# A change to a kernel

A Trainium2 kernel in Tile. Each change is traced through the code before it is run; then its result is given, and at the end why.

## The inputs

From the reference program:

~~~python
D_MODEL = 1024
BATCH = 1
SEQ = 1024
DEPTH = 1
POOL_WINDOWS = (2, 4, 8, 16)
POOL_WIDTH = D_MODEL // 2
POOL_GROUP = POOL_WIDTH // len(POOL_WINDOWS)
N_HEADS = 8
QK_NOPE = 64
QK_ROPE = 32
QK_HEAD = QK_NOPE + QK_ROPE
V_HEAD = 64
ATTN_WIDTH = N_HEADS * V_HEAD
Q_LORA = D_MODEL // 4
KV_LORA = D_MODEL // 8
MIX_WIDTH = POOL_WIDTH + ATTN_WIDTH
IN_SPLITS = (POOL_WIDTH, POOL_WIDTH, Q_LORA, KV_LORA, QK_ROPE, ATTN_WIDTH)
IN_WIDTH = sum(IN_SPLITS)
ROPE_THETA = 10000.0
Q_BLOCK = 128
EPS = 1e-6
kernel_name = "hybrid_pool_mla_adaln_encoder_layer"
_drawn_inputs = setup_inputs
def setup_inputs(seed: int = 0) -> dict:
    key = jax.random.key(seed)
    ks = jax.random.split(key, 20)
    L, D = DEPTH, D_MODEL
    nrm = lambda k, shape, fan: jax.random.normal(k, shape, jnp.float32) * fan ** -0.5
    gain = lambda k, shape: 1.0 + 0.05 * jax.random.normal(k, shape, jnp.float32)
    return {
        "x": jax.random.normal(ks[0], (BATCH, SEQ, D), jnp.float32),
        "c": jax.random.normal(ks[1], (BATCH, D), jnp.float32),
        "positions": jnp.tile(jnp.arange(SEQ, dtype=jnp.int32)[None, :], (BATCH, 1)),
        "ada_w": nrm(ks[2], (L, D, 3 * D), D) * 0.5,
        "ada_b": 0.02 * jax.random.normal(ks[3], (L, 3 * D), jnp.float32),
        "norm_g": gain(ks[4], (L, D)),
        "w_in": nrm(ks[5], (L, D, IN_WIDTH), D),
        "pool_w": nrm(ks[6], (L, len(POOL_WINDOWS), POOL_GROUP, POOL_GROUP), POOL_GROUP),
        "pool_scale": gain(ks[7], (L, POOL_WIDTH)),
        "g_q_lat": gain(ks[8], (L, Q_LORA)),
        "w_uq": nrm(ks[9], (L, Q_LORA, N_HEADS * QK_HEAD), Q_LORA),
        "g_kv_lat": gain(ks[10], (L, KV_LORA)),
        "w_ukv": nrm(ks[11], (L, KV_LORA, N_HEADS * (QK_NOPE + V_HEAD)), KV_LORA),
        "g_qnorm": gain(ks[12], (L, QK_HEAD)),
        "g_knorm": gain(ks[13], (L, QK_HEAD)),
        "w_out": nrm(ks[14], (L, MIX_WIDTH, D), MIX_WIDTH),
    }
def setup_inputs(seed=0):
    import zlib
    import numpy as np
    out = dict(_drawn_inputs(seed))
    spreads = {}
    factors = {'ada_b': 5.407,
     'norm_g': 5.913,
     'pool_scale': 8.0,
     'g_q_lat': 8.0,
     'w_uq': 4.902,
     'g_kv_lat': 8.0,
     'g_qnorm': 8.0,
     'g_knorm': 8.0}
    for name, (base, spread) in spreads.items():
        noise = np.random.default_rng([zlib.crc32(name.encode()), seed]).standard_normal(out[name].shape)
        drawn = base * np.exp(spread * noise) if base else spread * noise
        out[name] = __import__('jax').numpy.asarray(drawn.astype(out[name].dtype))
    for name, factor in factors.items():
        out[name] = (out[name] * factor).astype(out[name].dtype)
    return out
~~~

## The kernel

This version passes the check below. Parts that the changes do not touch are left out, as marked.

~~~python
from contextlib import ExitStack
import concourse.bass as bass
import concourse.tile as tile
from concourse import mybir
from concourse._compat import with_exitstack
from concourse.masks import make_identity
F32 = mybir.dt.float32
F32R = mybir.dt.float32r
F16 = mybir.dt.float16
I32 = mybir.dt.int32
AF = mybir.ActivationFunctionType
ALU = mybir.AluOpType
AX = mybir.AxisListType
PSUM = bass.MemoryType.PSUM
P = 128
S = 1024
D = 1024
NK = 8
H = 8
LAT = 416
HD = 96
HW = 97
VW = 130
EPS = 1e-6
WINDOWS = (2, 4, 8, 16)
MAGIC = 12582912.0
TWO_PI_PARTS = (6.28125, 0.001934051513671875, 1.255422830581665e-06, 2.430839973754928e-10)
INV_2PI = 0.15915494309189535
GC = 384
XH = 6
XS = (0, 1)
YX = (1, 2)
SMK = 0
SQ = 512
TBK = 4
YS = (8, 9, 10, 11, 12, 13)
NF = 6
LAG = 6
RR = (1,)
RS = 4
ONE = ()
GTG = ("xl5", "xh6", "xl6", "xh7")
RT = ("xh4", "xl4", "xh5", "xh1")
LN2 = 0.6931471805599453
SM_AB, SM_NG, SM_GL, SM_PS, SM_INV, SM_EDGE, SM_N = 0, 24, 32, 35, 39, 55, 119
@with_exitstack
def body(ctx, tc, small, cond, xT, ada_sc, ada_sh, ada_gt, w_lat, w_fm, pool_w, w_uq, w_ukv, gains, pos, w_out, out):
    nc = tc.nc
    V, A, G, T, SY = nc.vector, nc.scalar, nc.gpsimd, nc.tensor, nc.sync
    def f32(ap):
        return ap.bitcast(F32)
    cp = ctx.enter_context(tc.tile_pool(name="const", bufs=1))
    wp = ctx.enter_context(tc.tile_pool(name="wring", bufs=2))
    xp = ctx.enter_context(tc.tile_pool(name="xsplit", bufs=1))
    def const(shape, name, dt=F32):
        return cp.tile(shape, dt, tag=name, name=name)
# ... lines 57 to 69 left out
    ebias = const([P, 1], "ebias")
    V.memset(ebias, 6.0 * LN2)
    ab1 = const([P, NK], "ab1")
    a_col = const([P, NK], "a_col")
# ... lines 74 to 80 left out
    esc = const([P, 1], "esc")
    nesc = const([P, 1], "nesc")
    xh = [xp.tile([P, S], F32R, tag=f"xh{k}", name=f"xh{k}") for k in range(NK)]
    xl = [xp.tile([P, S], F32R, tag=f"xl{k}", name=f"xl{k}") for k in range(NK)]
    def mod_col(dst, w, cb):
        V.scalar_tensor_tensor(w, w, 1.0, cb, ALU.mult, ALU.mult, accum_out=dst)
    def rsqrt0(y, v):
        V.tensor_scalar(y.bitcast(I32), v.bitcast(I32), 1, None, ALU.logical_shift_right)
        V.tensor_scalar(y.bitcast(I32), y.bitcast(I32), -1.0, 1597463007.0, ALU.mult, ALU.add)
    def rsqrt_(tmp, dst, ssq, n, d):
        v, t = tmp[:, 0, :n], tmp[:, 1, :n]
        V.tensor_scalar(v, ssq, 1.0 / d, EPS, ALU.mult, ALU.add)
        rsqrt0(dst, v)
        for _ in range(3):
            V.tensor_tensor(t, dst, dst, ALU.mult)
            V.scalar_tensor_tensor(t, t, -0.5, v, ALU.mult, ALU.mult)
            V.scalar_tensor_tensor(dst, t, 1.5, dst, ALU.add, ALU.mult)
    pre = ctx.enter_context(ExitStack())
    bank = pre.enter_context(tc.tile_pool(name="psB", bufs=7, space=PSUM))
    smallp = pre.enter_context(tc.tile_pool(name="psC", bufs=1, space=PSUM))
    def bk(name):
        return bank.tile([P, 512], F32, tag="b", name=name)
    def sbk(name):
        return smallp.tile([P, 512], F32, tag="sm", name=name)
    fm_ps = {}
    def fm_weights(i):
        raw = wp.tile([P, NK, P], F32, tag="raw", name=f"fraw{i}")
        SY.dma_start(raw, w_fm[i])
        hi = wp.tile([P, NK, P], F32R, tag="whi", name=f"whi{i}")
        lo = wp.tile([P, NK, P], F32R, tag="wlo", name=f"wlo{i}")
        for k in range(NK):
            ak = a_col[:, k:k + 1]
            A.activation(hi[:, k, :], raw[:, k, :], AF.Copy, scale=ak)
            V.scalar_tensor_tensor(lo[:, k, :], raw[:, k, :], ak, f32(hi[:, k, :]), ALU.mult, ALU.subtract)
        return raw, hi, lo
    def fm_bias(i, pb):
        G.tensor_tensor(pb, pb, shift.unsqueeze(2).broadcast_to([P, NK, P]), ALU.mult)
        for n in (4, 2, 1):
            G.tensor_tensor(pb[:, :n], pb[:, :n], pb[:, n:2 * n], ALU.add)
        psb = sbk(f"psb{i}")
        T.matmul(psb[:, 0:1], pb[:, 0, :], ones[:, 0:1], start=True, stop=True)
        V.tensor_copy(bias_fm[:, i:i + 1], psb[:, 0:1])
    def fm_mm(i, hi, lo, k0=0, k1=NK):
        if k0 == 0:
            fm_ps[i] = [bk(f"fps{i}_{n}") for n in range(2)]
        ps = fm_ps[i]
        for k in range(k0, k1):
            for j, (w, x_) in enumerate(((hi, xh), (hi, xl), (lo, xh))):
                for n in range(2):
                    T.matmul(ps[n], w[:, k, :], x_[k][:, n * 512:(n + 1) * 512],
                             start=(k == 0 and j == 0), stop=(k == NK - 1 and j == 2))
        return ps
    fm_w = {}
    def fm_tile(i):
        if i not in fm_w:
            fm_w[i] = fm_weights(i)
        raw, hi, lo = fm_w.pop(i)
        if i + 1 < 12:
            fm_w[i + 1] = fm_weights(i + 1)
        ps = fm_mm(i, hi, lo)
        fm_bias(i, raw)
        return ps
    tab = ctx.enter_context(ExitStack())
    tb = tab.enter_context(tc.tile_pool(name="tab", bufs=1, side="right"))
    TA = tb.tile([P, NK, 32], F32, tag="TA", name="TA")
    TB = tb.tile([P, NK, 32], F32, tag="TB", name="TB")
    krr = tb.tile([P, NK, 32], F32, tag="krr", name="krr")
    rqk = tb.tile([P, 2, NK, H], F32, tag="rqk", name="rqk")
    up = ctx.enter_context(ExitStack())
    mp = up.enter_context(tc.tile_pool(name="mid", bufs=1, side="right"))
    lat = mp.tile([P, NK, LAT], F32, tag="lat", name="lat")
    rlat = mp.tile([P, 2, NK], F32, tag="rlat", name="rlat")
    gn = rb[:, 704:896].rearrange("p (i c) -> p i c", i=2)
    ggk = mp.tile([P, 64], F32, tag="ggk", name="ggk")
    gqr, gkr = gn[:, 0, 64:], gn[:, 1, 64:]
    KA = krr
    KB = mp.tile([P, NK, 32], F32, tag="KB", name="KB")
    pos_i = mp.tile([P, NK], I32, tag="pos_i", name="pos_i")
    posf = mp.tile([P, NK], F32, tag="posf", name="posf")
    wu_tags = ("wuqh", "wuql", "wkvh", "wkvl")
    with ExitStack() as pa:
        ap = pa.enter_context(tc.tile_pool(name="pA", bufs=1))
        cb = ap.tile([P, D], F32, tag="cb", name="cb")
        SY.dma_start(sm, small)
        SY.dma_start(cb, cond)
        A.activation(cb, cb, AF.Silu)
        wlh = [ap.tile([P, LAT], F32R, tag=f"wlh{k}", name=f"wlh{k}") for k in range(NK)]
        wll = [ap.tile([P, LAT], F32R, tag=f"wll{k}", name=f"wll{k}") for k in range(NK)]
        wlr = [ap.tile([P, LAT], F32, tag=f"wlr{k}", name=f"wlr{k}") for k in range(NK)]
        sumsq = ap.tile([P, S], F32, tag="sumsq", name="sumsq")
        a_raw = ap.tile([P, NK], F32, tag="a_raw", name="a_raw")
        sh_raw = ap.tile([P, NK], F32, tag="sh_raw", name="sh_raw")
        NT1 = 7
        lps = [bk(f"lps{t}") for t in range(NT1)]
        def lat_mm(ps, t, k, passes=(0, 1, 2)):
            ts_ = slice(t * P, (t + 1) * P)
            for i in passes:
                l, r = ((xh, wlh), (xh, wll), (xl, wlh))[i]
                T.matmul(ps[:, :LAT], l[k][:, ts_], r[k], start=(k == 0 and i == 0),
                         stop=(k == NK - 1 and i == 2))
        ascs = []
        for k in range(NK):
            pool, tag = (wp, "raw") if k in (0, 1, 6, 7) else (mp, wu_tags[k - 2])
            ascs.append(pool.tile([P, D], F32, tag=tag, name=f"asc{k}"))
        def lat_prep(k):
            xr = ap.tile([P, S], F32, tag="xr", name=f"xr{k}", bufs=3)
            asc = ascs[k]
            SY.dma_start(asc, ada_sc[k])
            if k == 0:
                V.tensor_scalar(ab1, adab_s[:, 8:16], 1.0, None, ALU.add)
            SY.dma_start(xr, xT[k])
            SY.dma_start(wlr[k], w_lat[k])
            mod_col(a_raw[:, k:k + 1], asc, cb)
            V.tensor_scalar(a_col[:, k:k + 1], a_raw[:, k:k + 1], ab1[:, k:k + 1], ng_s[:, k:k + 1],
                            ALU.add, ALU.mult)
            A.activation(xh[k], xr, AF.Copy)
            G.tensor_tensor(xl[k], xr, f32(xh[k]), ALU.subtract)
            A.activation(wlh[k], wlr[k], AF.Copy, scale=a_col[:, k:k + 1])
            V.scalar_tensor_tensor(wll[k], wlr[k], a_col[:, k:k + 1], f32(wlh[k]), ALU.mult, ALU.subtract)
            return xr
        def lat_sq(k, xr):
            if k == 0:
                A.activation(sumsq, xr, AF.Square)
            else:
                sq = ap.tile([P, S], F32, tag="sq", name=f"sq{k}", bufs=2)
                A.activation(sq, xr, AF.Square)
                for eng, c_ in ((V, slice(0, SQ)), (G, slice(SQ, S))):
                    eng.tensor_tensor(sumsq[:, c_], sumsq[:, c_], sq[:, c_], ALU.add)
        def small_loads():
            SY.dma_start(gn, gains)
            SY.dma_start(pos_i, pos)
        def tables():
            V.tensor_tensor(ggk, gn[:, 0, 0:64], gn[:, 1, 0:64], ALU.mult)
            gm = rb[:, 512:704].rearrange("p (i c) -> p i c", i=3)
            p2 = ap.tile([P, 4], F32, tag="p2", name="p2")
            for i, g_ in enumerate((ggk, gqr, gkr)):
                n = g_.shape[1]
                V.scalar_tensor_tensor(gm[:, i, :n], g_, -1.0, g_, ALU.mult, ALU.max)
                V.tensor_reduce(p2[:, i:i + 1], gm[:, i, :n], AX.X, ALU.max)
            V.tensor_scalar(p2[:, 0:3], p2[:, 0:3], 1e-15, 1e15, ALU.max, ALU.min)
            V.tensor_scalar(p2[:, 0:3].bitcast(I32), p2[:, 0:3].bitcast(I32), 0x7F800000, None, ALU.bitwise_and)
# ... lines 222 to 268 left out
        rsqrt_(ap.tile([P, 2, NK], F32, tag="rx", name="rx"), rstd, pst[:, :NK], NK, D)
# ... lines 270 to 273 left out
        for d in range(NK):
            if d < 4:
                ash = mp.tile([P, D], F32, tag=wu_tags[d], name=f"ash{d}")
            elif d < 7:
                ash = ap.tile([P, D], F32, tag="xr", name=f"ash{d}", bufs=3)
            else:
                ash = ap.tile([P, D], F32, tag="sq", name=f"ash{d}", bufs=2)
# ... lines 281 to 285 left out
        for t in range(NK):
            dg = ap.tile([P, P], F32, tag="dg", name=f"dg{t}", bufs=3)
# ... lines 288 to 295 left out
        lacc = ap.tile([P, LAT], F32, tag="lacc", name="lacc")
# ... lines 297 to 306 left out
        for t in range(NK):
            V.scalar_tensor_tensor(lat[:, t, :], lat[:, t, :], rstd[:, t:t + 1], lbias, ALU.mult, ALU.add)
            for j, (c0, c1) in enumerate(((0, 256), (256, 384))):
                jk = ap.tile([P, 256], F32, tag="ljk", name=f"ljk{t}{j}", bufs=2)
                A.activation(jk[:, :c1 - c0], lat[:, t, c0:c1], AF.Square, accum_out=lssq[:, j, t:t + 1])
        wuqh = mp.tile([P, 2, 768], F32R, tag="wuqh", name="wuqh")
        wuql = mp.tile([P, 2, 768], F32R, tag="wuql", name="wuql")
        wkvh = mp.tile([P, 1024], F32R, tag="wkvh", name="wkvh")
        wkvl = mp.tile([P, 1024], F32R, tag="wkvl", name="wkvl")
        for k in range(2):
            uqr = ap.tile([P, 768], F32, tag="xr", name=f"uqr{k}", bufs=3)
# ... lines 318 to 321 left out
        ukr = ap.tile([P, 1024], F32, tag="xr", name="ukr", bufs=3)
# ... lines 323 to 325 left out
        rsqrt_(cp.tile([P, 2, NK], F32, tag="rq", name="rq"), rlat[:, 0, :], lssq[:, 0, :], NK, 256)
        rsqrt_(cp.tile([P, 2, NK], F32, tag="rk", name="rk"), rlat[:, 1, :], lssq[:, 1, :], NK, 128)
        sqv = ap.tile([P, 512], F32, tag="sq", name="sqv", bufs=2)
# ... lines 329 to 339 left out
    qp = ctx.enter_context(tc.tile_pool(name="qkv", bufs=1, reuse_waits="tile"))
    QT = qp.tile([P, NK, H, HD], F32, tag="QT", name="QT")
    KT = qp.tile([P, NK, H, HD], F32, tag="KT", name="KT")
    VT = qp.tile([P, NK, H, VW], F16, tag="VT", name="VT")
    G.memset(VT[:, :, :, 64:65], 1.0)
    yp = [qp.tile([P, S], F32, tag="yp0", name="yp0")]
    upl = up.enter_context(tc.tile_pool(name="pU", bufs=1, side="right"))
    ssq = upl.tile([P, 2, NK, H], F32, tag="ssq", name="ssq")
    kr2 = upl.tile([P, NK], F32, tag="kr2", name="kr2")
    rkv = upl.tile([P, NK], F32, tag="rkv", name="rkv")
    V.tensor_scalar(rkv, rlat[:, 1, :], vsc, None, ALU.mult)
    def rope_key():
        V.tensor_tensor(KA, lat[:, :, 384:416], KA, ALU.mult)
        V.tensor_tensor(KB, lat[:, :, 384:416], KB, ALU.mult)
        V.tensor_tensor(krr[:, :, 0:16], KA[:, :, 0:16], KB[:, :, 16:32], ALU.subtract)
        V.tensor_tensor(krr[:, :, 16:32], KA[:, :, 16:32], KB[:, :, 0:16], ALU.add)
    def rb_mul(dst, ps):
        for n in range(2):
            V.tensor_tensor(dst[:, n * 512:(n + 1) * 512], ps[n], rb[:, n * 512:(n + 1) * 512], ALU.mult)
    def up_tr(t):
        pt = sbk(f"pt{t}")
        for j in range(3):
            T.transpose(pt[:, j * P:(j + 1) * P], lat[:, t, j * P:(j + 1) * P], ident)
        lth = upl.tile([P, 3, P], F32R, tag="lth", name=f"lth{t}", bufs=2)
        ltl = upl.tile([P, 3, P], F32R, tag="ltl", name=f"ltl{t}", bufs=2)
        p3 = pt[:, :384].rearrange("p (j c) -> p j c", j=3)
        A.activation(lth, p3, AF.Copy)
        V.tensor_tensor(ltl, p3, f32(lth), ALU.subtract)
        return lth, ltl
    def up_tok(t, lth, ltl):
        rq = rlat[:, 0, t:t + 1]
        rk = rlat[:, 1, t:t + 1]
        for n in range(2):
# ... lines 373 to 380 left out
            A.activation(pqv, pqv, AF.Square, scale=rq)
            V.tensor_reduce(ssq[:, 0, t, n * 4:n * 4 + 4], pqv, AX.X, ALU.add)
        pkv = []
        for n in range(2):
            pk = bk(f"pk{t}{n}")
            for i, (l, r) in enumerate(((lth, wkvh), (lth, wkvl), (ltl, wkvh))):
                T.matmul(pk, l[:, 2, :], r[:, n * 512:(n + 1) * 512], start=(i == 0), stop=(i == 2))
            pkv.append(pk.rearrange("p (h d) -> p h d", h=H))
        V.scalar_tensor_tensor(KT[:, t, :, 0:64], pkv[0], rk, ggk.unsqueeze(1).broadcast_to([P, H, 64]),
                               ALU.mult, ALU.mult)
        A.activation(pkv[0], pkv[0], AF.Square, scale=rk)
        V.tensor_reduce(ssq[:, 1, t, :], pkv[0], AX.X, ALU.add)
        A.activation(VT[:, t, :, 0:64], pkv[1], AF.Copy, scale=rkv[:, t:t + 1])
        V.scalar_tensor_tensor(VT[:, t, :, 65:129], pkv[1], rkv[:, t:t + 1], VT[:, t, :, 0:64],
                               ALU.mult, ALU.subtract)
        jk = upl.tile([P, 32], F32, tag="jk", name=f"jk{t}", bufs=2)
        A.activation(jk, lat[:, t, 384:416], AF.Square, accum_out=kr2[:, t:t + 1])
    def up_norm():
        V.tensor_tensor(ssq[:, 1], ssq[:, 1], kr2.unsqueeze(2).broadcast_to([P, NK, H]), ALU.add)
        tmp = upl.tile([P, 2, P], F32, tag="lth", name="rh", bufs=2)
        rsqrt_(tmp, rqk.rearrange("p a t h -> p (a t h)"), ssq.rearrange("p a t h -> p (a t h)"), 2 * NK * H, 96)
        V.tensor_scalar(rqk[:, 0], rqk[:, 0], 128.0 * HD ** -0.5, None, ALU.mult)
        V.tensor_scalar(rqk[:, 1], rqk[:, 1], ksc, None, ALU.mult)
# ... lines 404 to 409 left out
    for t in range(NK):
        if t == 2:
            fm_w[2] = fm_weights(2)
        nxt = up_tr(t + 1) if t + 1 < NK else None
        up_tok(t, *lt)
        lt = nxt
# ... lines 416 to 419 left out
    gp = ctx.enter_context(tc.tile_pool(name="gates", bufs=1, reuse_waits="tile"))
    yp += [gp.tile([P, S], F32, tag=f"yp{i}", name=f"yp{i}") for i in range(1, 4)]
    dpx = ctx.enter_context(ExitStack())
    dp = dpx.enter_context(tc.tile_pool(name="pD", bufs=1, side="right", reuse_waits="tile"))
    def pool_sums(gi, ps):
        w = WINDOWS[gi]
        u = dp.tile([P, S + 16], F32, tag="t0", name=f"u{gi}")
        G.memset(u[:, 0:8], 0.0)
        G.memset(u[:, S + 8:], 0.0)
        uc = u[:, 8:S + 8]
        rb_mul(uc, ps)
        A.activation(uc, uc, AF.Identity, bias=bias_fm[:, 2 * gi + 1:2 * gi + 2])
        s_ = gp.tile([P, S + 16], F32, tag="gT0", name=f"s{gi}_0")
        G.tensor_tensor(s_[:, 1:S + 15], u[:, 0:S + 14], u[:, 1:S + 15], ALU.add)
        lo_, m = 1, 1
        for lev in range(gi):
            n_ = gp.tile([P, S + 16], F32, tag=f"gT{1 - lev % 2}", name=f"s{gi}_{lev + 1}")
            l2, h2 = lo_ + m, S + 16 - lo_ - m
            G.tensor_tensor(n_[:, l2:h2], s_[:, l2 - m:h2 - m], s_[:, l2 + m:h2 + m], ALU.add)
            s_, lo_, m = n_, l2, m * 2
        hw = w // 2
        V.tensor_tensor(s_[:, 8:8 + hw], s_[:, 8:8 + hw], edge_s[:, gi * 16:gi * 16 + hw], ALU.mult)
        V.tensor_tensor(s_[:, S + 8 - hw:S + 8], s_[:, S + 8 - hw:S + 8],
                        edge_s[:, gi * 16 + 8:gi * 16 + 8 + hw], ALU.mult)
        sc = s_[:, 8:S + 8]
        V.scalar_tensor_tensor(sc, sc, 1.0 / w, uc, ALU.mult, ALU.subtract)
        dh = gp.tile([P, S], F32R, tag="gT2", name=f"dh{gi}")
        dl = gp.tile([P, S], F32R, tag="gT3", name=f"dl{gi}")
        A.activation(dh, sc, AF.Copy)
        V.tensor_tensor(dl, sc, f32(dh), ALU.subtract)
        return dh, dl
    def pool_map(gi, dh, dl):
        pwr = dp.tile([P, P], F32, tag="pwr", name=f"pwr{gi}")
        SY.dma_start(pwr, pool_w[gi])
        pwh = dp.tile([P, P], F32R, tag="pwh", name=f"pwh{gi}")
        pwl = dp.tile([P, P], F32R, tag="pwl", name=f"pwl{gi}")
# ... lines 456 to 464 left out
    def up_tail(t):
        V.tensor_tensor(QT[:, t], QT[:, t], rqk[:, 0, t, :].unsqueeze(2).broadcast_to([P, H, HD]), ALU.mult)
        V.tensor_tensor(KT[:, t, :, 0:64], KT[:, t, :, 0:64],
                        rqk[:, 1, t, :].unsqueeze(2).broadcast_to([P, H, 64]), ALU.mult)
        V.tensor_tensor(KT[:, t, :, 64:], krr[:, t, :].unsqueeze(1).broadcast_to([P, H, 32]),
                        rqk[:, 1, t, :].unsqueeze(2).broadcast_to([P, H, 32]), ALU.mult)
        ra = dp.tile([P, H, 32], F32, tag="ra", name=f"ra{t}")
        rbt = dp.tile([P, H, 32], F32, tag="rbt", name=f"rbt{t}")
        V.tensor_tensor(ra, QT[:, t, :, 64:], TA[:, t, :].unsqueeze(1).broadcast_to([P, H, 32]), ALU.mult)
        V.tensor_tensor(rbt, QT[:, t, :, 64:], TB[:, t, :].unsqueeze(1).broadcast_to([P, H, 32]), ALU.mult)
        V.tensor_tensor(QT[:, t, :, 64:80], ra[:, :, 0:16], rbt[:, :, 16:32], ALU.subtract)
        V.tensor_tensor(QT[:, t, :, 80:96], ra[:, :, 16:32], rbt[:, :, 0:16], ALU.add)
    pend = None
    for gi in range(4):
        if gi == 0:
            up_tail(0)
        else:
            rb_mul(yp[gi], fm_tile(2 * gi))
            A.activation(yp[gi], yp[gi], AF.Silu, bias=bias_fm[:, 2 * gi:2 * gi + 1])
        ps = fm_tile(2 * gi + 1) if gi else fm_ps[1]
        if pend is not None:
            pool_map(*pend)
        pend = (gi, *pool_sums(gi, ps))
        if gi:
            up_tail(2 * gi - 1)
# ... lines 490 to 492 left out
    def gate_tile(i, ps):
        gT[i] = gp.tile([P, S], F32, tag=f"gT{i}", name=f"gT{i}")
        rb_mul(gT[i], ps)
        A.activation(gT[i], gT[i], AF.Silu, bias=bias_fm[:, 8 + i:9 + i])
    gate_tile(0, fm_tile(8))
    ps = fm_tile(9)
    pool_map(*pend)
    gate_tile(1, ps)
    dpx.close()
    tab.close()
    dpx = ctx.enter_context(ExitStack())
    dp = dpx.enter_context(tc.tile_pool(name="pD2", bufs=1, side="right", reuse_waits="tile"))
    ep = ctx.enter_context(tc.tile_pool(name="pE", bufs=2, reuse_waits="tile"))
    qs, ks, mx = {}, {}, {}
    rs = [bk, bk]
    srcs = {}
    def src_init(b, tiles):
        srcs[b] = tiles
        for w in range(2):
            V.memset(tiles[w][:, :, :, 0:1], 0.0)
            V.memset(tiles[w][:, :, :, HW:], 0.0)
        V.memset(tiles[1][:, 0, :, 0:1], 1.0)
    def conv_hi(h, w, t0=0, t1=NK):
        V.tensor_copy(srcs[h % 2][w][:, 0, t0:t1, 1:HW], (QT, KT)[w][:, t0:t1, h, :])
    def conv_lo(h, w, eng, t0=0, t1=NK):
        s_ = srcs[h % 2][w]
        eng.tensor_tensor(s_[:, 1, t0:t1, 1:HW], (QT, KT)[w][:, t0:t1, h, :], s_[:, 0, t0:t1, 1:HW], ALU.subtract)
    def turn(h, w):
        if h == 0:
            d_ = (dp.tile([P, 2, S], F16, tag="t2", name="q0") if w == 0 else
                  dp.tile([P, 2, S], F16, tag="t3", name="k0"))
        else:
            d_ = xp.tile([P, 2, S], F16, tag=f"x{'hl'[w]}{h % 3}", name=f"{'qk'[w]}{h}")
        SY.dma_start_transpose(d_.rearrange("p a (t c) -> p (a t) c", c=P),
                               srcs[h % 2][w].rearrange("p a t c -> p (a t c)"))
        (qs, ks)[w][h] = (d_[:, 0], d_[:, 1])
    def prep_max(h, qt, n, r=None):
        if qt == 0 and n == 0:
            mx[h] = ep.tile([P, 4, 2], F32, tag="mx", name=f"mx{h}")
        ps = rs[n if r is None else r](f"rs{h}{qt}{n}")
        T.matmul(ps, qs[h][0][:HW, qt * P:(qt + 1) * P], ks[h][0][:HW, n * 512:(n + 1) * 512],
                 start=True, stop=True)
        V.tensor_reduce(mx[h][:, qt, n:n + 1], ps, AX.X, ALU.max)
    nms = {}
    def prep_nm(h):
        nms[h] = ep.tile([P, 4], F32R, tag="nm", name=f"nm{h}")
        V.tensor_reduce(nms[h], mx[h], AX.X, ALU.max, negate=True)
    def prep_row(h):
        nm = nms[h]
        ps = rs[0](f"row{h}")
        for i in range(4):
            T.matmul(ps[0:1, i * P:(i + 1) * P], nm[:, i:i + 1], identr, start=True, stop=True)
        A.activation(qs[h][0][0:1, 0:512], ps[0:1, :], AF.Copy)
    src_init(0, [dp.tile([P, 2, NK, P], F16, tag=f"t{w}", name=f"src0{w}") for w in range(2)])
    for w in (1, 0):
# ... lines 548 to 552 left out
    for j in range(8):
        ps = fm_mm(11, hi, lo, j, j + 1)
        if 2 <= j < 6:
            prep_max(0, j - 2, 0)
            prep_max(0, j - 2, 1)
        if j == 4:
            src_init(1, [xp.tile([P, 2, NK, P], F16, tag=f"x{a}3", name=f"src1{a}") for a in "hl"])
# ... lines 560 to 563 left out
        if j == 5:
            prep_nm(0)
        if j == 6:
            prep_row(0)
    fm_bias(11, raw)
    gT[3] = gp.tile([P, S], F32, tag="gT3", name="gT3")
    rb_mul(gT[3], ps)
    pre.close()
    ctx.enter_context(tc.manual_schedule())
    stp = ctx.enter_context(tc.tile_pool(name="psS", bufs=2, space=PSUM, reuse_waits="tile"))
    avp = ctx.enter_context(tc.tile_pool(name="psV", bufs=1, space=PSUM, reuse_waits="tile"))
    rsp = ctx.enter_context(tc.tile_pool(name="psR", bufs=1, space=PSUM, reuse_waits="tile"))
    rs[0] = lambda name: rsp.tile([P, 512], F32, tag="rx", name=name)
    rs[1] = lambda name: rsp.tile([P, 512], F32, tag="ry", name=name)
    jobs = [(h, st_ // 4, st_ % 4) for h in range(H) for st_ in range(8)]
    stt, pfs, pas, pts, bps = {}, {}, {}, {}, {}
    ring = [0]
    def a_tile(shape, name):
        pool, tag = ((xp, "xl5"), (xp, "xh6"), (xp, "xl6"), (xp, "xh7"),
                     (wp, "whi"), (wp, "wlo"), (wp, "whi"), (wp, "wlo"))[ring[0] % 8]
        ring[0] += 1
        return pool.tile(shape, F16, tag=tag, name=name)
    def scores(i, n):
        h, hf, j = jobs[i]
        if n == 0:
            if hf and j in RR:
                stt[i] = [rs[m](f"st{h}{hf}{j}") for m in range(2)]
            else:
                t_ = stp.tile([P, 2, 512], F32, tag="st", name=f"st{h}{hf}{j}")
                stt[i] = [t_[:, 0], t_[:, 1], t_]
        qh_, ql_ = qs[h]
        kh_, kl_ = ks[h]
        if hf == 0:
            kt = j * 2 + n
            for a, (l, r) in enumerate(((kh_, qh_), (kh_, ql_), (kl_, qh_))):
                T.matmul(stt[i][n], l[:HW, kt * P:(kt + 1) * P], r[:HW, 0:512], start=(a == 0), stop=(a == 2))
            return
        qt = 4 + j
        for a, (l, r) in enumerate(((qh_, kh_), (qh_, kl_), (ql_, kh_))):
            T.matmul(stt[i][n], l[:HW, qt * P:(qt + 1) * P], r[:HW, n * 512:(n + 1) * 512],
                     start=(a == 0), stop=(a == 2))
        if n == 0:
            bps[i] = ep.tile([P, 2], F32, tag="bp", name=f"bp{h}{j}")
        V.tensor_reduce(bps[i][:, n:n + 1], stt[i][n], AX.X, ALU.max)
        if n == 1:
            b_ = bps[i]
            V.tensor_scalar(b_[:, 0:1], b_[:, 0:1], b_[:, 1:2], nesc, ALU.max, ALU.mult)
            V.tensor_scalar(b_[:, 0:1], b_[:, 0:1], 6.0 * LN2, None, ALU.add)
    def expo(i):
        h, hf, j = jobs[i]
        pfs[i] = xp.tile([P, 2, 512], F32, tag=("xh4", "xl4", "xh5")[i % 3], name=f"p{h}{hf}{j}")
        st = stt.pop(i)
        bias = bps.pop(i)[:, 0:1] if hf else ebias
        if len(st) == 3:
            A.activation(pfs[i], st[2], AF.Exp, bias=bias, scale=esc)
        else:
            for n in range(2):
                A.activation(pfs[i][:, n], st[n], AF.Exp, bias=bias, scale=esc)
    def p_hi(i):
        h, hf, j = jobs[i]
        pas[i] = a_tile([P, 2, 2, 512], f"ph{h}{hf}{j}")
        A.activation(pas[i][:, 0], pfs[i], AF.Copy)
    def p_lo(i, eng, c_):
        eng.tensor_tensor(pas[i][:, 1, :, c_], pfs[i][:, :, c_], pas[i][:, 0, :, c_], ALU.subtract)
    def p_turn(i):
        h, hf, j = jobs[i]
        if hf:
            pts[i] = a_tile([P, 2 * NK, P], f"pt{h}{j}")
            SY.dma_start_transpose(pts[i], pas.pop(i).rearrange("p a n c -> p (a n c)"))
    avt = {}
    opair = {}
    def attend(i, n):
        h, hf, j = jobs[i]
        if j == 0 and n == 0:
            avt[0] = avp.tile([P, 2, 512], F32, tag="av", name=f"av{h}{hf}")
        def acc(qt, kt, hi, lo):
            o_ = avt[0][:, qt // 2, (qt % 2) * 256:(qt % 2) * 256 + 129]
            T.matmul(o_, hi, VT[:, kt, h, 0:129], start=kt == 0 and qt % 2 == 0, stop=False, skip_group_check=True)
            T.matmul(o_[:, 0:65], lo, VT[:, kt, h, 0:65], start=False, stop=kt == NK - 1, skip_group_check=True)
        if hf == 0:
            for qt in range(4):
                c_ = slice(qt * P, (qt + 1) * P)
                acc(qt, j * 2 + n, pas[i][:, 0, n, c_], pas[i][:, 1, n, c_])
            if n:
                pas.pop(i)
        else:
            for kt in range(4 * n, 4 * n + 4):
                acc(j, kt, pts[i][:, kt], pts[i][:, NK + kt])
    ovs = {}
    def out_copy(i):
        h, hf, _ = jobs[i]
        a4 = avt[0].rearrange("p b (i c) -> p (b i) c", i=2)
        ov = ovs[h, hf] = rb[:, hf * 512:hf * 512 + 260].rearrange("p (i c) -> p i c", i=4)
        A.activation(ov, a4[:, :, 64:129], AF.Copy)
        V.tensor_tensor(ov[:, :, 1:], a4[:, :, 0:64], ov[:, :, 1:], ALU.add)
    def out_norm(i):
        h, hf, _ = jobs[i]
        ov = ovs.pop((h, hf))
        rec = ep.tile([P, 4, 1], F32, tag="rec", name=f"rec{h}{hf}")
        V.tensor_scalar(rec, ov[:, :, 0:1], vsc, None, ALU.mult)
        V.reciprocal(rec, rec)
        if h % 2 == 0 and hf == 0:
            opair[0] = xp.tile([P, 2, 4, P], F32, tag="xl7", name=f"op{h}")
        V.tensor_tensor(opair[0][:, hf, :, (h % 2) * 64:(h % 2) * 64 + 64], ov[:, :, 1:],
                        rec.broadcast_to([P, 4, 64]), ALU.mult)
    last = []
    def out_tr(i, pt=None):
        h, hf, _ = jobs[i]
        pt = rs[0](f"yt{h}{hf}") if pt is None else pt
        for j in range(4):
            T.transpose(pt[:, j * P:(j + 1) * P], opair[0][:, hf, j, :], ident)
        c_ = slice(hf * 512, hf * 512 + 512)
        if h < H - 1:
            V.tensor_tensor(gT[h // 2][:, c_], pt, gT[h // 2][:, c_], ALU.mult)
        else:
            if hf == 0:
                last.append(dp.tile([P, S], F32, tag="t3", name="ylast"))
            V.tensor_copy(last[0][:, c_], pt)
    yh, yl = [None] * NK, [None] * NK
    yq, yk = [], []
    def y_split(k, halves=(0, 1), parts=(0, 1)):
        if not yq:
            yq.append(qp.tile([P, 6, S], F32R, tag="QT", name="yq"))
            yk.append(qp.tile([P, 6, S], F32R, tag="KT", name="yk"))
        if 0 in halves and 0 in parts and k < 6:
            t_, j = (yq, yk)[k // 3][0], 2 * (k % 3)
            yh[k], yl[k] = t_[:, j], t_[:, j + 1]
        elif 0 in halves and 0 in parts:
            pool, th, tl = ((xp, "xh0", "xl0"), (dp, "t1", "t2"))[k - 6]
            yh[k] = pool.tile([P, S], F32R, tag=th, name=f"yh{k}")
            yl[k] = pool.tile([P, S], F32R, tag=tl, name=f"yl{k}")
# ... lines 695 to 698 left out
        if 1 in parts:
            V.tensor_tensor(yl[k][:, c_], y[:, c_], f32(yh[k][:, c_]), ALU.subtract)
    ow = {}
    def out_load(d):
        raw = wp.tile([P, NK, P], F32, tag="raw", name=f"oraw{d}")
        SY.dma_start(raw, w_out[d])
        ow[d] = [raw]
    def out_split(d, halves=(0, 1), parts=(0, 1), eng=V):
        if 0 in halves and 0 in parts:
            for m, tag in enumerate(("whi", "wlo")):
                ow[d].append(xp.tile([P, NK, P], F32R, tag=f"x{'hl'[m]}{3 - d}", name=f"o{tag}{d}") if d < 2 else
                             wp.tile([P, NK, P], F32R, tag=tag, name=f"o{tag}{d}"))
        raw, hi, lo = ow[d]
        c_ = slice(halves[0] * 4, halves[-1] * 4 + 4)
        if 0 in parts:
            A.activation(hi[:, c_], raw[:, c_], AF.Copy)
        if 1 in parts:
            eng.tensor_tensor(lo[:, c_], raw[:, c_], f32(hi[:, c_]), ALU.subtract)
    gc = {}
    def gate_cols(d):
        agt = xp.tile([P, D], F32, tag=GTG[d % 4], name=f"agt{d}")
        SY.dma_start(agt, ada_gt[d])
        gc[d] = agt
    extra = {}
    XE = G
    def at(h, step, f, *a):
        extra.setdefault((h, step), []).append((f, a))
    at(4, 0, out_load, 0)
    at(4, 0, out_load, 1)
    for n in range(2):
        for part in range(2):
            for d in range(2):
                at(XH + d, XS[part] + 4 * n, out_split, d, (n,), (part,), XE)
            at(6 + n, YX[part] + 4 - 4 * n, y_split, 0, (n,), (part,))
    xr, ps = {}, {}
    def res_load(d):
        xr[d] = xp.tile([P, S], F32, tag=RT[d % 4], name=f"xres{d}")
        SY.dma_start(xr[d], xT[d])
    def new(d):
        if d % 3:
            t_ = stp.tile([P, 2, 512], F32, tag="st", name=f"ops{d}")
            ps[d] = [t_[:, 0], t_[:, 1]]
        else:
            ps[d] = [rs[n](f"ops{d}_{n}") for n in range(2)]
    def fill(d, k0, k1, ns=(0, 1)):
        hi, lo = ow[d][1:]
        for k in range(k0, k1):
            for j, (w_, y_) in enumerate(((hi, yh), (hi, yl), (lo, yh))):
                for n in ns:
                    T.matmul(ps[d][n], w_[:, k, :], y_[k][:, n * 512:(n + 1) * 512],
                             start=(k == 0 and j == 0), stop=(k == NK - 1 and j == 2))
    def out_end(d, n):
        c_ = slice(n * 512, n * 512 + 512)
        V.scalar_tensor_tensor(xr[d][:, c_], ps[d][n], gate[:, d:d + 1], xr[d][:, c_], ALU.mult, ALU.add)
        if d == NK - 1:
            SY.dma_start(out[d][:, c_], xr[d][:, c_])
        elif n:
            SY.dma_start(out[d], xr[d])
    at(7, 8, new, 0)
    for k in range(NF):
        at(7, 8 + k, fill, 0, k, k + 1)
    for k in range(1, 7):
        at(7, YS[k - 1], y_split, k)
    for i in range(len(jobs) + LAG + 1):
        live = i < len(jobs)
        h, step = i // 8, i % 8
        a_ = i - LAG
        av_ok = 0 <= a_ < len(jobs)
        do_max = live and step < 4 and h + 1 < H
        e_ = i - 1 if 0 <= i - 1 < len(jobs) else None
        if live:
            scores(i, 0)
        if do_max:
            prep_max(h + 1, step, 0, 1 if step in ONE else 0)
        if live and h + 2 < H and step < 4:
            c_ = (1 - step // 2, step % 2 * 4, step % 2 * 4 + 4)
            conv_hi(h + 2, *c_)
            conv_lo(h + 2, c_[0], G, *c_[1:])
            if step % 2:
                turn(h + 2, c_[0])
        if 0 <= a_ - 1 < len(jobs) and jobs[a_ - 1][2] == 3:
            out_norm(a_ - 1)
        if e_ is not None and jobs[e_][1] == 0:
            expo(e_)
        if 0 <= i - 2 < len(jobs):
            p_hi(i - 2)
            p_lo(i - 2, G, slice(0, GC))
        if e_ is not None and jobs[e_][1]:
            expo(e_)
        if live:
            scores(i, 1)
        if av_ok:
            attend(a_, 0)
        if 0 <= i - 3 < len(jobs):
            p_lo(i - 3, V, slice(GC, 512))
            pfs.pop(i - 3)
            p_turn(i - 3)
        if do_max:
            prep_max(h + 1, step, 1, 1)
            if step == 3:
                prep_nm(h + 1)
        if live and step == RS and h + 1 < H:
            prep_row(h + 1)
        if 0 <= a_ - 2 < len(jobs) and jobs[a_ - 2][2] == 3 and jobs[a_ - 2][0] % 2:
            out_tr(a_ - 2, None if live else stp.tile([P, 2, 512], F32, tag="st", name="yt7")[:, 0])
        if av_ok:
            attend(a_, 1)
            if jobs[a_][2] == 3:
                out_copy(a_)
        for f, a in extra.pop((min(h, H - 1), i - 8 * min(h, H - 1)), []):
            f(*a)
    assert not extra
    fill(0, NF, 7)
    out_tr(len(jobs) - 1, avp.tile([P, 2, 512], F32, tag="av", name="ytl")[:, 0])
    A.activation(gT[3], gT[3], AF.Silu, bias=bias_fm[:, 11:12])
    cb2 = dp.tile([P, D], F32, tag="t0", name="cb2")
    SY.dma_start(cb2, cond)
    A.activation(cb2, cb2, AF.Silu)
    V.tensor_tensor(gT[3], last[0], gT[3], ALU.mult)
    y_split(7)
    for d in range(2):
        res_load(d)
# ... lines 821 to 826 left out
    for d in range(NK):
        mod_col(gate[:, d:d + 1], gc.pop(d), cb2)
        if d + 4 < NK:
            gate_cols(d + 4)
        if d == 3:
            out_split(2)
    V.tensor_tensor(gate, gate, adab_s[:, 16:24], ALU.add)
    fill(1, 4, 8)
    for d in range(2, NK):
# ... lines 836 to 839 left out
        if d == 2:
# ... lines 841 to 847 left out
            continue
        for ns in ((0,), (1,)) if d == NK - 1 else ((0, 1),):
            fill(d, 0, 8, ns)
        if d + 1 < NK:
# ... lines 852 to 854 left out
_INV = [1.0, 0.5623413324356079, 0.3162277638912201, 0.17782793939113617, 0.10000000149011612,
# ... lines 856 to 858 left out
def _layout(x, c, positions, ada_w, ada_b, norm_g, w_in, pool_w, pool_scale, g_q_lat, w_uq,
            g_kv_lat, w_ukv, g_qnorm, g_knorm, w_out):
    import numpy as np
    def cols(v):
        return v.reshape(-1, P).T
    w = w_in[0]
    aw = ada_w[0]
# ... lines 866 to 893 left out
    )
    return {k: np.ascontiguousarray(v) for k, v in a.items()}
def kernel(**inputs):
    import numpy as _np
# ... lines 898 to 903 left out
    for name, a in arrays.items():
        feed[f"in_{name}"] = a
        args.append(nc.dram_tensor(f"in_{name}", a.shape, mybir.dt.from_np(a.dtype), kind="ExternalInput").ap())
    args.append(nc.dram_tensor("out_0_dram", (NK, P, S), F32, kind="ExternalOutput").ap())
    with _tile.TileContext(nc) as tc:
        body(tc, *args)
    r = _run(nc, [feed], core_ids=[0])
    return r.results[0]["out_0_dram"].reshape(D, S).T.reshape(1, S, D)
~~~

## The check

Each version is built for the chip and then run in the instruction-level simulator with its race detector on. The run must end, and the outputs must be finite and agree with the reference within bounds. A version can fail by a data race, a semaphore race, a deadlock, NaN or inf, wrong values, a read of memory that it has not written, or a refusal by the build. The simulator fills memory that was never written with NaN and refuses most reads of bytes that still belong to an earlier tile. Tile gives a tile its slot at its first write; tiles of one tag take their slots in the order in which the code first writes them, while other ready work may be reordered; a deadlock over slots is found when the kernel is built.

## Change 1, to the kernel above

~~~diff
--- before.py
+++ after.py
@@ -36,9 +36,9 @@
 YS = (8, 9, 10, 11, 12, 13)
 NF = 6
 LAG = 6
-RR = (1,)
-RS = 4
-ONE = ()
+RR = (2,)
+RSP = ((0, 1), (1, 0), (1, 1), (2, 0), (2, 1), (3, 0), (3, 1), (4, 0))
+YT = (2, 4)
 GTG = ("xl5", "xh6", "xl6", "xh7")
 RT = ("xh4", "xl4", "xh5", "xh1")
 LN2 = 0.6931471805599453
@@ -518,6 +518,8 @@
         s_ = srcs[h % 2][w]
         eng.tensor_tensor(s_[:, 1, t0:t1, 1:HW], (QT, KT)[w][:, t0:t1, h, :], s_[:, 0, t0:t1, 1:HW], ALU.subtract)
     def turn(h, w):
+        if w == 0 and h > 1:
+            G.memset(srcs[h % 2][0][:, 0, 0:4, 0:1], 0.0)
         if h == 0:
             d_ = (dp.tile([P, 2, S], F16, tag="t2", name="q0") if w == 0 else
                   dp.tile([P, 2, S], F16, tag="t3", name="k0"))
@@ -529,7 +531,7 @@
     def prep_max(h, qt, n, r=None):
         if qt == 0 and n == 0:
             mx[h] = ep.tile([P, 4, 2], F32, tag="mx", name=f"mx{h}")
-        ps = rs[n if r is None else r](f"rs{h}{qt}{n}")
+        ps = (rs[n] if r is None else r)(f"rs{h}{qt}{n}")
         T.matmul(ps, qs[h][0][:HW, qt * P:(qt + 1) * P], ks[h][0][:HW, n * 512:(n + 1) * 512],
                  start=True, stop=True)
         V.tensor_reduce(mx[h][:, qt, n:n + 1], ps, AX.X, ALU.max)
@@ -537,6 +539,11 @@
     def prep_nm(h):
         nms[h] = ep.tile([P, 4], F32R, tag="nm", name=f"nm{h}")
         V.tensor_reduce(nms[h], mx[h], AX.X, ALU.max, negate=True)
+    def turn_max(h):
+        s_ = srcs[h % 2][0]
+        V.tensor_reduce(s_[:, 0, 0:4, 0], mx[h], AX.X, ALU.max, negate=True)
+        SY.dma_start_transpose(qs[h][0][:, 0:512].rearrange("p (t c) -> p t c", c=P),
+                               s_[:, 0, 0:4, :].rearrange("p t c -> p (t c)"))
     def prep_row(h):
         nm = nms[h]
         ps = rs[0](f"row{h}")
@@ -577,16 +584,22 @@
     rs[1] = lambda name: rsp.tile([P, 512], F32, tag="ry", name=name)
     jobs = [(h, st_ // 4, st_ % 4) for h in range(H) for st_ in range(8)]
     stt, pfs, pas, pts, bps = {}, {}, {}, {}, {}
-    ring = [0]
-    def a_tile(shape, name):
-        pool, tag = ((xp, "xl5"), (xp, "xh6"), (xp, "xl6"), (xp, "xh7"),
-                     (wp, "whi"), (wp, "wlo"), (wp, "whi"), (wp, "wlo"))[ring[0] % 8]
+    rings = {"a": [0, (xp, "xl5"), (xp, "xh6"), (xp, "xl6"), (xp, "xh7"), (wp, "whi")],
+             "t": [0, (wp, "wlo"), (wp, "wlo"), (dp, "t2"), (dp, "t3")]}
+    def a_tile(r, shape, name):
+        ring = rings[r]
+        pool, tag = ring[1 + ring[0] % (len(ring) - 1)]
         ring[0] += 1
         return pool.tile(shape, F16, tag=tag, name=name)
+    alt = [0]
+    def rr(name):
+        alt[0] ^= 1
+        return rs[alt[0]](name)
     def scores(i, n):
         h, hf, j = jobs[i]
         if n == 0:
             if hf and j in RR:
+                bps[i] = ep.tile([P, 2], F32, tag="bp", name=f"bp{h}{j}")
                 stt[i] = [rs[m](f"st{h}{hf}{j}") for m in range(2)]
             else:
                 t_ = stp.tile([P, 2, 512], F32, tag="st", name=f"st{h}{hf}{j}")
@@ -602,8 +615,12 @@
         for a, (l, r) in enumerate(((qh_, kh_), (qh_, kl_), (ql_, kh_))):
             T.matmul(stt[i][n], l[:HW, qt * P:(qt + 1) * P], r[:HW, n * 512:(n + 1) * 512],
                      start=(a == 0), stop=(a == 2))
-        if n == 0:
-            bps[i] = ep.tile([P, 2], F32, tag="bp", name=f"bp{h}{j}")
+        if len(stt[i]) == 3:
+            if n:
+                bps[i] = ep.tile([P, 2], F32, tag="bp", name=f"bp{h}{j}")
+                V.tensor_reduce(bps[i][:, 0:1], stt[i][2], AX.XY, ALU.max)
+                V.tensor_scalar(bps[i][:, 0:1], bps[i][:, 0:1], nesc, 6.0 * LN2, ALU.mult, ALU.add)
+            return
         V.tensor_reduce(bps[i][:, n:n + 1], stt[i][n], AX.X, ALU.max)
         if n == 1:
             b_ = bps[i]
@@ -621,14 +638,14 @@
                 A.activation(pfs[i][:, n], st[n], AF.Exp, bias=bias, scale=esc)
     def p_hi(i):
         h, hf, j = jobs[i]
-        pas[i] = a_tile([P, 2, 2, 512], f"ph{h}{hf}{j}")
+        pas[i] = a_tile("a", [P, 2, 2, 512], f"ph{h}{hf}{j}")
         A.activation(pas[i][:, 0], pfs[i], AF.Copy)
     def p_lo(i, eng, c_):
         eng.tensor_tensor(pas[i][:, 1, :, c_], pfs[i][:, :, c_], pas[i][:, 0, :, c_], ALU.subtract)
     def p_turn(i):
         h, hf, j = jobs[i]
         if hf:
-            pts[i] = a_tile([P, 2 * NK, P], f"pt{h}{j}")
+            pts[i] = a_tile("t", [P, 2 * NK, P], f"pt{h}{j}")
             SY.dma_start_transpose(pts[i], pas.pop(i).rearrange("p a n c -> p (a n c)"))
     avt = {}
     opair = {}
@@ -669,7 +686,7 @@
     last = []
     def out_tr(i, pt=None):
         h, hf, _ = jobs[i]
-        pt = rs[0](f"yt{h}{hf}") if pt is None else pt
+        pt = rr(f"yt{h}{hf}") if pt is None else pt
         for j in range(4):
             T.transpose(pt[:, j * P:(j + 1) * P], opair[0][:, hf, j, :], ident)
         c_ = slice(hf * 512, hf * 512 + 512)
@@ -677,7 +694,7 @@
             V.tensor_tensor(gT[h // 2][:, c_], pt, gT[h // 2][:, c_], ALU.mult)
         else:
             if hf == 0:
-                last.append(dp.tile([P, S], F32, tag="t3", name="ylast"))
+                last.append(dp.tile([P, S], F32, tag="t0", name="ylast"))
             V.tensor_copy(last[0][:, c_], pt)
     yh, yl = [None] * NK, [None] * NK
     yq, yk = [], []
@@ -706,7 +723,7 @@
     def out_split(d, halves=(0, 1), parts=(0, 1), eng=V):
         if 0 in halves and 0 in parts:
             for m, tag in enumerate(("whi", "wlo")):
-                ow[d].append(xp.tile([P, NK, P], F32R, tag=f"x{'hl'[m]}{3 - d}", name=f"o{tag}{d}") if d < 2 else
+                ow[d].append(xp.tile([P, NK, P], F32R, tag=f"x{'hl'[m]}{d + 2}", name=f"o{tag}{d}") if d < 2 else
                              wp.tile([P, NK, P], F32R, tag=tag, name=f"o{tag}{d}"))
         raw, hi, lo = ow[d]
         c_ = slice(halves[0] * 4, halves[-1] * 4 + 4)
@@ -764,12 +781,14 @@
         h, step = i // 8, i % 8
         a_ = i - LAG
         av_ok = 0 <= a_ < len(jobs)
-        do_max = live and step < 4 and h + 1 < H
+        rsu = [RSP.index((step, p_)) if live and h + 1 < H and (step, p_) in RSP else None for p_ in range(2)]
         e_ = i - 1 if 0 <= i - 1 < len(jobs) else None
         if live:
             scores(i, 0)
-        if do_max:
-            prep_max(h + 1, step, 0, 1 if step in ONE else 0)
+        if rsu[0] is not None:
+            prep_max(h + 1, *divmod(rsu[0], 2), rr)
+            if rsu[0] == 7:
+                turn_max(h + 1)
         if live and h + 2 < H and step < 4:
             c_ = (1 - step // 2, step % 2 * 4, step % 2 * 4 + 4)
             conv_hi(h + 2, *c_)
@@ -793,14 +812,14 @@
             p_lo(i - 3, V, slice(GC, 512))
             pfs.pop(i - 3)
             p_turn(i - 3)
-        if do_max:
-            prep_max(h + 1, step, 1, 1)
-            if step == 3:
-                prep_nm(h + 1)
-        if live and step == RS and h + 1 < H:
-            prep_row(h + 1)
-        if 0 <= a_ - 2 < len(jobs) and jobs[a_ - 2][2] == 3 and jobs[a_ - 2][0] % 2:
-            out_tr(a_ - 2, None if live else stp.tile([P, 2, 512], F32, tag="st", name="yt7")[:, 0])
+        if rsu[1] is not None:
+            prep_max(h + 1, *divmod(rsu[1], 2), rr)
+            if rsu[1] == 7:
+                turn_max(h + 1)
+        y_ = next((a_ - YT[hf] for hf in (0, 1) if 0 <= a_ - YT[hf] < len(jobs) and
+                   jobs[a_ - YT[hf]][1:] == (hf, 3) and jobs[a_ - YT[hf]][0] % 2), None)
+        if y_ is not None:
+            out_tr(y_, None if live else stp.tile([P, 2, 512], F32, tag="st", name="yt7")[:, 0])
         if av_ok:
             attend(a_, 1)
             if jobs[a_][2] == 3:
@@ -811,7 +830,7 @@
     fill(0, NF, 7)
     out_tr(len(jobs) - 1, avp.tile([P, 2, 512], F32, tag="av", name="ytl")[:, 0])
     A.activation(gT[3], gT[3], AF.Silu, bias=bias_fm[:, 11:12])
-    cb2 = dp.tile([P, D], F32, tag="t0", name="cb2")
+    cb2 = dp.tile([P, D], F32, tag="t3", name="cb2")
     SY.dma_start(cb2, cond)
     A.activation(cb2, cb2, AF.Silu)
     V.tensor_tensor(gT[3], last[0], gT[3], ALU.mult)
~~~

### Trace

1. Hunks in order.
 - Constants: `RR=(2,)`, an eight-entry `RSP`, `YT=(2,4)`; `RS` and `ONE` go.
 - `turn`: a GpSimd memset of column 0, blocks 0:4, of `srcs[h % 2][0]` for h > 1.
 - `prep_max`: `r` becomes a callable.
 - `turn_max`: a reduce into an F16 source column, then a transposing DMA over `qs[h][0][:, 0:512]`.
 - `a_tile`: one ring becomes "a" (xl5, xh6, xl6, xh7, whi) and "t" (wlo, wlo, t2, t3). `rr` alternates rx and ry.
 - `scores`: one AX.XY reduce over the two-bank `st` tile; `bp` is allocated elsewhere.
 - `p_hi`, `p_turn`: ring names. `out_tr`: `rr`, and ylast in t0.
 - `out_split`: tags xh2/xl2 for d=0, xh3/xl3 for d=1.
 - Main loop: `RSP` placement of the maxima, `turn_max`, and `out_tr` timing. cb2 moves to t3.

2. `RSP` counts. The index in `RSP` gives (qt, n) by `divmod(u, 2)`: (0,1)→(0,0), (1,0)→(0,1), (1,1)→(1,0), (2,0)→(1,1), (2,1)→(2,0), (3,0)→(2,1), (3,1)→(3,0), (4,0)→(3,1). `mx[h]` is made at u=0, the first visited. All eight columns are written before `turn_max(h + 1)` at step 4, and the `rsu[1] == 7` branch never fires. Head 0 still uses `prep_nm(0)` and `prep_row(0)`, both still defined, and `r` is None there, so `rs[n]` is called.

3. Does the source still hold head h+1 when `turn_max(h+1)` runs in head h, step 4? During head h, `conv_hi(h+2, ...)` writes `srcs[h % 2]`, the other pair. `srcs[(h+1) % 2][0]` is next overwritten by head h+3 at head h+1, steps 2 and 3, because `c_ = (1 - step // 2, ...)` gives w=0 there. Rows 1..96 are therefore rewritten with identical values, and only row 0 changes.

4. Is row 0 right? `mx[h][:, qt, n]` has the query on the partition. The reduce of [P,4,2] over X gives [P,4], matching `s_[:, 0, 0:4, 0]`. Block t, partition p, lands in column t*128+p of row 0, the same layout that `turn` yields. The key source has `V.memset(tiles[1][:, 0, :, 0:1], 1.0)`, and both low parts have 0 in column 0, so score = q·k − max once. Blocks 4..7 keep 0, as the hf=1 path needs, which subtracts through its bias. The old path also ended in F16 through `A.activation(qs[h][0][0:1, 0:512], ps[0:1, :], AF.Copy)`, so range and rounding are alike.

5. Does a stale maximum enter a later head's own maxima? `turn_max(1)` leaves −max in srcs[1] column 0; head 3 reuses it. `turn(3, 0)` first runs `G.memset(srcs[h % 2][0][:, 0, 0:4, 0:1], 0.0)`. Head 2 had a clean column, since head 0 never used `turn_max`. Head 1 has the `src_init` zeros. The memset conflicts with the earlier DMA's read and the next DMA reads it; both are tile accesses that Tile orders with semaphores.

6. Is the new DMA legal? Source [128,512] F16, destination [128,4,128] F16 in SBUF starting at the tile's start: 2-byte, 128 partitions, 2048 contiguous bytes per destination partition. The Trainium skill's DMA page asks for HWDGE, SBUF destination, 2-byte dtype and one transposing stream. All printed transposes are on `SY`, so no second stream appears. The maxima's matmuls read `qs[h+1]` before it is rewritten, and `scores` of head h+1 read it afterwards; both are dependencies on one tile. The F16 reduce is a max, which selects and does not sum, into SBUF, so the narrow PSUM write rule does not apply.

7. Ring "a": job n takes entry n%5 at iteration n+2. The previous holder, n−5, if hf=0, is last read by `attend(n-5, 1)` at iteration n+1. That is one iteration earlier, so the slot is free in program order. For hf=1 the last reader is the DMA at n−5+3. For n=5: xl5, job 0 read at iteration 6, new write at 7. whi has two slots. For n=63: xh7, previous job 58 is hf=0 and read at 64, write at 65. Each tile is 4096 bytes, equal to an [P,1024] F32 or [P,8,128] F32R slot.

8. Ring "t": four hf=1 jobs per head take wlo, wlo, t2, t3. Head 0: job 4 at i=7, 5 at 8, 6 at 9 into t2, 7 at 10 into t3. t2 and t3 held q0 and k0, whose last read is `scores(7, 1)` at i=7. A pt is written at n+3 and read until n+6; its slot returns at n+11. The final ones are job 62 in t2 (read at 68) and 63 in t3 (69). `y_split(7)` on t2 and cb2 on t3 come after the loop.

9. ylast in t0: src0 for w=0 is last used by `turn_max(6)` at head 5, step 4 (i=44). ylast is first written at i=67. cb2 no longer shares that tag, and ylast is still live when cb2 is filled, so the swap is consistent.

10. `out_split`: d=0 takes xh2/xl2 at i=48. Those hold q5 and k5 (5%3=2), last read by scores at i=47. d=1 takes xh3/xl3 at i=56; srcs[1][0] in xh3 is last read by `turn_max(7)` at i=52. With the old order d=0 would have met it at 48, before that use; the new tags avoid it.

11. `out_tr` timing. For odd h', hf=0 runs at i=8h'+3+2+6=8h'+11, after `out_norm` at 8h'+10. hf=1 runs at 8h'+7+4+6=8h'+17. Does `opair[0]` get replaced first? The next even head's `out_norm` is at 8(h'+1)+3+1+6=8h'+18, one iteration later. For h'=7, hf=0 is i=67 with the `stp` tile; hf=1 would be 73, beyond the loop's last i=70, and the explicit call after the loop does it. h'=5, hf=1 is i=57, before `y_split` of any gT at 67 or later.

12. rx and ry: the RR tiles are taken at step 6 and read by `expo` at step 7. `rr` runs only at steps 0 to 4 (maxima) and at steps 1 and 3 (`out_tr`), and each of those tiles is consumed by its Vector instruction at once. `new(0)` at i=64 follows the last RR expo at 63. No slot waits on a later instruction under `manual_schedule`.

13. `scores`: for a three-entry `stt` the reduce reads [P,2,512] after both halves (n=1), giving one value; the next line gives max*nesc+6 ln 2, algebraically the old result. Two banks are read by one Vector instruction, which the Trainium skill's advanced-details page allows. One PSUM tensor input is used. `nesc` is a [P,1] fp32 pointer already accepted as scalar. `bp`: at step 6, j=2 is allocated while j=1's is still unread, and j=0's was read at step 5; two slots suffice. For j=3, allocated at n=1 of step 7, j=2's was just read.

14. PSUM use stays 4+2+1+1=8 banks, and no SBUF tag is added or enlarged beyond its 4096-byte holder.

15. Every suspicion closes. The riskiest new access is the F16 reduce plus the transpose back over `qs[h][0]`. It is closed by the `srcs[h % 2]` parity and the memset in `turn`. What remains is a builder objection to the F16 reduce output or to the XY form, which nothing printed supports. The forecast is a pass.

Verdict before the run: it passes the check (chance of passing: 82 in 100).

### Result

The version passed the check.

## Why change 1 passed

A near version deadlocked:

~~~text
DeadlockException: Deadlock detected!
Tile owhi0_4149 (needed by I-4151, InstActivation from kernel.py::731) is waiting for a slot of tag 'xh3' of pool 'xsplit' (bufs=1); all of that tag's slots are held by src1h_2279.
Tile st602_4192 (needed by I-4193, InstMatmult from kernel.py::612) is waiting for a slot of tag 'st' of pool 'psS' (bufs=2); all of that tag's slots are held by st600_4114, st601_4152.
If the tiles on a line above must be live at the same time, raise bufs= for their tag or give some of them another tag.
  line 927, in kernel: with _tile.TileContext(nc) as tc:
~~~

From that version to this one:

~~~diff
--- before.py
+++ after.py
@@ -695,5 +695,5 @@
         else:
             if hf == 0:
-                last.append(dp.tile([P, S], F32, tag="t3", name="ylast"))
+                last.append(dp.tile([P, S], F32, tag="t0", name="ylast"))
             V.tensor_copy(last[0][:, c_], pt)
     yh, yl = [None] * NK, [None] * NK
@@ -724,5 +724,5 @@
         if 0 in halves and 0 in parts:
             for m, tag in enumerate(("whi", "wlo")):
-                ow[d].append(xp.tile([P, NK, P], F32R, tag=f"x{'hl'[m]}{3 - d}", name=f"o{tag}{d}") if d < 2 else
+                ow[d].append(xp.tile([P, NK, P], F32R, tag=f"x{'hl'[m]}{d + 2}", name=f"o{tag}{d}") if d < 2 else
                              wp.tile([P, NK, P], F32R, tag=tag, name=f"o{tag}{d}"))
         raw, hi, lo = ow[d]
@@ -831,5 +831,5 @@
     out_tr(len(jobs) - 1, avp.tile([P, 2, 512], F32, tag="av", name="ytl")[:, 0])
     A.activation(gT[3], gT[3], AF.Silu, bias=bias_fm[:, 11:12])
-    cb2 = dp.tile([P, D], F32, tag="t0", name="cb2")
+    cb2 = dp.tile([P, D], F32, tag="t3", name="cb2")
     SY.dma_start(cb2, cond)
     A.activation(cb2, cb2, AF.Silu)
~~~

The change extends the life of head 7's source tile. `turn_max(7)` writes and reads `srcs[1][0]`, in slot `xh3`, at head 6 step 4 (i=52). In the kernel before the change, the last use was `turn(7, 0)` at i=43, so `owhi0` could take `xh3` at i=48.

The passing version keeps this right with `tag=f"x{'hl'[m]}{d + 2}"`. At i=48, d=0 takes `xh2`/`xl2`, whose q5 and k5 are last read by scores at i=47. At i=56, d=1 takes `xh3`/`xl3`, after i=52.

The near version had `{3 - d}`, so `owhi0` asked for `xh3` at i=48. Its message says exactly that: `owhi0` waits for `xh3`, held by `src1h`. It adds that `st602` (i=50) waits behind `st600` and `st601`. The likely link is that `expo` for `st600` is issued at i=49, after the blocked `owhi0` activation on the same ScalarE queue. The scores then stop before i=52 and `src1h` is never released.

The deciding rule comes from the message, the stated checker rule and the queue order that `manual_schedule` fixes: a first write needs a free slot, and the holder's last use must not depend on work queued behind that write. No page is needed.

The trace in hindsight. Step 10 decided it: it placed `turn_max(7)` at i=52 and found that the old tags meet `xh3` at 48, which is the near version's deadlock. Step 15 ranks the F16 reduce and transpose as riskiest instead.

Step 6 is false in "2048 contiguous bytes per destination partition": `qs[h][0][:, 0:512]` in F16 is 512 × 2 = 1024 bytes.

Step 11's "before y_split of any gT at 67 or later" rests on left-out `y_split` lines.

The pass settles step 15's doubt about the builder accepting the F16 reduce and the XY form; it settles nothing about the chip.

To carry over. When a change adds a later use of a tile in a one-slot tag, recompute its last use and compare it with the first write of every later tile of that tag, following the in-order queues in between.
